# Rework of the last token tile in the closing FFN epilogue: where its sum and gain product are held, and when the previous tile is normalised

A Trainium2 kernel in raw Bass, reviewed for correctness before it was run.

## The reference

~~~python
import jax, jax.numpy as jnp
from jax import lax
import numpy as np
D_MODEL = 1024
BATCH = 1
SEQ = 1024
DEPTH = 1
HEAD_DIM = 64
Q_BLOCK = 128
CONV_WIDTH = 3
CONV_CH = 256
DSA_HEADS = 4
IDX_HEADS = 4
IDX_DIM = 64
DSA_TOPK_MAX = 256
FOX_HEADS = 4
SWA_HEADS = 4
SWA_KV_HEADS = 2
WINDOW = 128
N_BRANCH = 4
BRANCH_WIDTH = 256
D_FF = -(-8 * D_MODEL // (3 * 256)) * 256
RMS_EPS = 1e-6
N_MOD = 6
IN_SIZES = (
    CONV_CH, CONV_CH, CONV_CH,
    DSA_HEADS * HEAD_DIM, HEAD_DIM, HEAD_DIM,
    IDX_HEADS * IDX_DIM, IDX_DIM, IDX_HEADS,
    FOX_HEADS * HEAD_DIM, FOX_HEADS * HEAD_DIM, FOX_HEADS * HEAD_DIM, FOX_HEADS,
    SWA_HEADS * HEAD_DIM, SWA_KV_HEADS * HEAD_DIM, SWA_KV_HEADS * HEAD_DIM,
    N_BRANCH * D_MODEL,
)
IN_WIDTH = sum(IN_SIZES)
kernel_name = "hybrid_gated_parallel_mixers"
def _split(z, sizes):
    offs = [int(o) for o in np.cumsum(sizes)[:-1]]
    return jnp.split(z, offs, axis=-1)
def _alibi_slopes(n):
    return jnp.asarray(2.0 ** (-8.0 * np.arange(1, n + 1) / n), dtype=jnp.float32)
def _rmsnorm(x, g):
    xf = x.astype(jnp.float32)
    y = xf * lax.rsqrt(jnp.mean(xf * xf, axis=-1, keepdims=True) + RMS_EPS)
    return (y * g.astype(jnp.float32)).astype(x.dtype)
def _to_blocks(a, bsz, nb):
    return jnp.moveaxis(a.reshape(bsz, nb, Q_BLOCK, *a.shape[2:]), 1, 0)
def _short_conv(u, b_gate, c_gate, w_conv):
    z = c_gate * u
    kern = w_conv[:, None, :].astype(z.dtype)
    y = lax.conv_general_dilated(z, kern, window_strides=(1,), padding=[(CONV_WIDTH - 1, 0)],
                                 dimension_numbers=('NWC', 'WIO', 'NWC'),
                                 feature_group_count=z.shape[-1])
    return b_gate * y
def _dsa(q, k, v, qi, ki, wi, slopes):
    bsz, L = q.shape[:2]
    nb = L // Q_BLOCK
    topk = min(DSA_TOPK_MAX, L // 4)
    scale = HEAD_DIM ** -0.5
    key_pos = jnp.arange(L)
    def blk(args):
        qb, qib, wib, t0 = args
        qpos = t0 + jnp.arange(Q_BLOCK)
        s = jnp.einsum('bqhd,bkd->bqhk', qib, ki).astype(jnp.float32)
        score = jnp.einsum('bqh,bqhk->bqk', wib.astype(jnp.float32), jax.nn.relu(s))
        causal = key_pos[None, :] <= qpos[:, None]
        score = jnp.where(causal[None], score, -jnp.inf)
        _, idx = lax.top_k(score, topk)
        kg = jax.vmap(lambda kb, ib: kb[ib])(k, idx)
        vg = jax.vmap(lambda vb, ib: vb[ib])(v, idx)
        dist = qpos[None, :, None] - idx
        logits = jnp.einsum('bqhd,bqkd->bhqk', qb, kg).astype(jnp.float32) * scale
        logits = logits - slopes[None, :, None, None] * dist[:, None].astype(jnp.float32)
        logits = jnp.where((dist >= 0)[:, None], logits, -jnp.inf)
        p = jax.nn.softmax(logits, axis=-1).astype(vg.dtype)
        return jnp.einsum('bhqk,bqkd->bqhd', p, vg)
    out = lax.map(blk, (_to_blocks(q, bsz, nb), _to_blocks(qi, bsz, nb), _to_blocks(wi, bsz, nb),
                        jnp.arange(nb) * Q_BLOCK))
    return jnp.moveaxis(out, 0, 1).reshape(bsz, L, DSA_HEADS * HEAD_DIM)
def _fox(q, k, v, f_logit):
    bsz, L = q.shape[:2]
    nb = L // Q_BLOCK
    scale = HEAD_DIM ** -0.5
    F = jnp.cumsum(jax.nn.log_sigmoid(f_logit.astype(jnp.float32)), axis=1)
    Ft = jnp.moveaxis(F, 1, 2)
    Fq_blocks = jnp.moveaxis(Ft.reshape(bsz, FOX_HEADS, nb, Q_BLOCK), 2, 0)
    key_pos = jnp.arange(L)
    def blk(args):
        qb, Fq, t0 = args
        qpos = t0 + jnp.arange(Q_BLOCK)
        logits = (jnp.einsum('bqhd,bkhd->bhqk', qb, k).astype(jnp.float32) * scale
                  + Fq[..., None] - Ft[:, :, None, :])
        causal = key_pos[None, :] <= qpos[:, None]
        logits = jnp.where(causal, logits, -jnp.inf)
        p = jax.nn.softmax(logits, axis=-1).astype(v.dtype)
        return jnp.einsum('bhqk,bkhd->bqhd', p, v)
    out = lax.map(blk, (_to_blocks(q, bsz, nb), Fq_blocks, jnp.arange(nb) * Q_BLOCK))
    return jnp.moveaxis(out, 0, 1).reshape(bsz, L, FOX_HEADS * HEAD_DIM)
def _swa(q, k, v, sinks, slopes):
    bsz, L = q.shape[:2]
    nb = L // Q_BLOCK
    G = SWA_HEADS // SWA_KV_HEADS
    scale = HEAD_DIM ** -0.5
    qb = q.reshape(bsz, nb, Q_BLOCK, SWA_KV_HEADS, G, HEAD_DIM)
    def band(a):
        a = a.reshape(bsz, nb, Q_BLOCK, SWA_KV_HEADS, HEAD_DIM)
        prev = jnp.pad(a[:, :-1], ((0, 0), (1, 0), (0, 0), (0, 0), (0, 0)))
        return jnp.concatenate([prev, a], axis=2)
    kb, vb = band(k), band(v)
    logits = jnp.einsum('bnqhgd,bnshd->bnhgqs', qb, kb).astype(jnp.float32) * scale
    i = jnp.arange(Q_BLOCK)[:, None]
    j = jnp.arange(2 * Q_BLOCK)[None, :]
    dist = i - j + Q_BLOCK
    key_ok = (jnp.arange(nb)[:, None, None] * Q_BLOCK + j[None] - Q_BLOCK) >= 0
    valid = (dist >= 0)[None] & (dist < WINDOW)[None] & key_ok
    sl = slopes.reshape(SWA_KV_HEADS, G)
    logits = logits - sl[None, None, :, :, None, None] * dist.astype(jnp.float32)
    logits = jnp.where(valid[None, :, None, None], logits, -jnp.inf)
    sink = jnp.broadcast_to(sinks.astype(jnp.float32).reshape(SWA_KV_HEADS, G)[None, None, :, :, None, None],
                            logits.shape[:-1] + (1,))
    p = jax.nn.softmax(jnp.concatenate([logits, sink], axis=-1), axis=-1)[..., :-1].astype(vb.dtype)
    out = jnp.einsum('bnhgqs,bnshd->bnqhgd', p, vb)
    return out.reshape(bsz, L, SWA_HEADS * HEAD_DIM)
def _mixer(h, w_in, conv_w, fox_bias, swa_sinks, w_branch, w_o, swa_slopes, dsa_slopes):
    bsz, L, _ = h.shape
    z = h @ w_in
    (a_u, a_b, a_c, d_q, d_k, d_v, d_qi, d_ki, d_wi,
     f_q, f_k, f_v, f_f, s_q, s_k, s_v, g) = _split(z, IN_SIZES)
    heads = lambda t, n, dh: t.reshape(bsz, L, n, dh)
    y_a = _short_conv(a_u, a_b, a_c, conv_w)
    y_d = _dsa(heads(d_q, DSA_HEADS, HEAD_DIM), d_k, d_v, heads(d_qi, IDX_HEADS, IDX_DIM),
               d_ki, d_wi, dsa_slopes)
    y_f = _fox(heads(f_q, FOX_HEADS, HEAD_DIM), heads(f_k, FOX_HEADS, HEAD_DIM),
               heads(f_v, FOX_HEADS, HEAD_DIM), f_f + fox_bias)
    y_s = _swa(heads(s_q, SWA_HEADS, HEAD_DIM), heads(s_k, SWA_KV_HEADS, HEAD_DIM),
               heads(s_v, SWA_KV_HEADS, HEAD_DIM), swa_sinks, swa_slopes)
    ys = jnp.stack([y_a, y_d, y_f, y_s], axis=2)
    proj = jnp.einsum('blnc,ncd->blnd', ys, w_branch)
    gates = jax.nn.sigmoid(g.reshape(bsz, L, N_BRANCH, D_MODEL))
    return jnp.sum(gates * proj, axis=2) @ w_o
def setup_inputs(seed: int = 0) -> dict:
    key = jax.random.key(seed)
    ks = jax.random.split(key, 16)
    nrm = lambda k, shape, s: jax.random.normal(k, shape, jnp.float32) * s
    return {
        "x": nrm(ks[0], (BATCH, SEQ, D_MODEL), 1.0),
        "c": nrm(ks[1], (BATCH, D_MODEL), 1.0),
        "w_ada": nrm(ks[2], (DEPTH, D_MODEL, N_MOD * D_MODEL), 0.5 * D_MODEL ** -0.5),
        "b_ada": nrm(ks[3], (DEPTH, N_MOD * D_MODEL), 0.02),
        "norm_g": 1.0 + nrm(ks[4], (DEPTH, 4, D_MODEL), 0.05),
        "w_in": nrm(ks[5], (DEPTH, D_MODEL, IN_WIDTH), D_MODEL ** -0.5),
        "conv_w": nrm(ks[6], (DEPTH, CONV_WIDTH, CONV_CH), CONV_WIDTH ** -0.5),
        "fox_bias": 2.0 + nrm(ks[7], (DEPTH, FOX_HEADS), 0.5),
        "swa_sinks": nrm(ks[8], (DEPTH, SWA_HEADS), 0.5),
        "w_branch": nrm(ks[9], (DEPTH, N_BRANCH, BRANCH_WIDTH, D_MODEL), BRANCH_WIDTH ** -0.5),
        "w_o": nrm(ks[10], (DEPTH, D_MODEL, D_MODEL), D_MODEL ** -0.5),
        "w_gate": nrm(ks[11], (DEPTH, D_MODEL, D_FF), D_MODEL ** -0.5),
        "w_up": nrm(ks[12], (DEPTH, D_MODEL, D_FF), D_MODEL ** -0.5),
        "w_down": nrm(ks[13], (DEPTH, D_FF, D_MODEL), D_FF ** -0.5),
    }
def reference(x, c, w_ada, b_ada, norm_g, w_in, conv_w, fox_bias, swa_sinks, w_branch, w_o,
              w_gate, w_up, w_down):
    slopes = _alibi_slopes(SWA_HEADS + DSA_HEADS)
    swa_slopes, dsa_slopes = slopes[:SWA_HEADS], slopes[SWA_HEADS:]
    for l in range(DEPTH):
        mod = jax.nn.silu(c) @ w_ada[l] + b_ada[l]
        sh1, sc1, g1, sh2, sc2, g2 = [m[:, None, :] for m in jnp.split(mod, N_MOD, axis=-1)]
        h = _rmsnorm(x, norm_g[l, 0]) * (1.0 + sc1) + sh1
        y = _mixer(h, w_in[l], conv_w[l], fox_bias[l], swa_sinks[l], w_branch[l], w_o[l],
                   swa_slopes, dsa_slopes)
        x = x + g1 * _rmsnorm(y, norm_g[l, 1])
        h = _rmsnorm(x, norm_g[l, 2]) * (1.0 + sc2) + sh2
        y = (jax.nn.silu(h @ w_gate[l]) * (h @ w_up[l])) @ w_down[l]
        x = x + g2 * _rmsnorm(y, norm_g[l, 3])
    return x
_drawn_inputs = setup_inputs
def setup_inputs(seed=0):
    import zlib
    import numpy as np
    out = dict(_drawn_inputs(seed))
    spreads = {}
    factors = {'fox_bias': 2.905, 'swa_sinks': 8.0}
    for name, (base, spread) in spreads.items():
        noise = np.random.default_rng([zlib.crc32(name.encode()), seed]).standard_normal(out[name].shape)
        drawn = base * np.exp(spread * noise) if base else spread * noise
        out[name] = __import__('jax').numpy.asarray(drawn.astype(out[name].dtype))
    for name, factor in factors.items():
        out[name] = (out[name] * factor).astype(out[name].dtype)
    return out
~~~

## The kernel before

This version failed with a data race:

~~~text
PsumBankConflict: PSUM bank conflict (core 0): Activation READ(ps) and the earlier DVE READ(ps) both use PSUM bank 7, partitions 0-31, and nothing orders them: the earlier instruction is DVE instruction #1569 and engine Activation is only synchronized with DVE instructions through #1568. Two engines may not access one 2048-byte PSUM bank within the same 32-partition quadrant at the same time, reads included and whether or not their bytes overlap (here partitions 0-127 on DVE and 0-127 on Activation): the bank is one single-ported RAM per partition and the hardware does not arbitrate. On trn2 the NEFF runs to completion and NRT reports TRAINIUM_NC_ERROR_TYPE_PSUM_COLLISION (NRT_EXEC_COMPLETED_WITH_ERR, code 1004), a colliding read can return corrupted data and a colliding Activation or DVE write is mostly dropped; measured for every pairing of a PE write, an Activation read or write and a DVE read or write in one block, clean across quadrants and across banks. Order the two with a semaphore wait, or put them on different banks. (neuron-cc's scheduler fences such pairs, in a pass concourse does not run; Tile serializes the accesses to each PSUM bank.)
Prior Instruction I-10637 : DVE TensorTensor wait:S[s_yf]>=176 out=[dt.float32@region_a_set+7680:[[8192, 128], [1, 512]]] in=[dt.float32@ps_set+3584:[[4096, 128], [1, 512]], dt.float32@region_c_set+1536:[[2048, 128], [1, 512]]] op=AluOpType.mult  update:S[s_y_gain]++1
[cut]
~~~

Parts that the change does not touch are left out, as marked.

~~~python
from contextlib import ExitStack, contextmanager
import concourse.bass as bass
from concourse import mybir
F32 = mybir.dt.float32
F32R = mybir.dt.float32r
BF16 = mybir.dt.bfloat16
ALU = mybir.AluOpType
ACT = mybir.ActivationFunctionType
P = 128
D = 1024
L = 1024
KT = D // P
TT = L // P
HALF = 512
HD = 64
HEADS = 4
BW = 256
BT = BW // P
FF = -(-8 * D // (3 * 256)) * 256
FT = FF // P
FG = FT // 2
TOPK = min(256, L // 4)
KB0 = TOPK // P
WINDOW = 128
EPS = 1e-6
SCORE_ROUNDS, SWA_ROUNDS = 3, (5, 7)
BIG = 1e30
TAKEN = -3e38
VD, VF, VS, VWI, VFF = 0, 64, 320, 448, 452
VN = 456
T_IDX, T_CONV, T_FOX, T_SWA, T_AFS = 0, 3, 9, 13, 16
T_DSA = T_AFS + 3 * KT - 1
T_LAST = T_DSA + 2
T_GD = T_LAST + 1
T_WO = T_GD + KT
T_FFN = T_WO + KT
GT = (KT + BT) * P
PIECES = (0, 3, 1, 5, 2, 4)
SLOTS = 6
OPERANDS, STEPS = 18, 14
STEP_BANK = (0, 1, 0, 1, 2, 3, 1)
STEP_NEW = (True, True, False, False, True, True, True)
WO_BANK = (0, 2, 4, 6, 2, 0, 4, 6)
NORM_BANK = (0, 4, 6, 2, 0, 2, 4, 6)
WO_TOGETHER = 3
FFN_FIRST = (0, 1, 3, 5, 2, 4)
ADA_LATE = [(chunk, k) for k in range(KT) for chunk in (2, 3, 4)] + [(2, KT)] + [(5, k) for k in range(KT + 1)]
ADA_G1, ADA_ALL = 2 * KT + 3 * KT + 1, 2 * KT + 4 * KT + 2
ADA_CUT = (0, 4, 8, 12, 16, 20, 25, 29, 34)
U_FOX, U_SWA, U_DSA = 0, HEADS * TT, HEADS * TT + TT
O_FOX, O_SWA, O_DSA = 0, 2 * TT, 3 * TT
O_END = O_DSA + 2 * TT
MIX0 = 1
UNSHIFTED = 6
SIDE_BLOCK = 5
SIDE_ROUNDS = {(0, 1): 2, (1, 0): 2, (2, 0): 2, (2, 1): 2, (3, 0): 1}
FILL = {3: (1, 2, 2, 2, 3, 2), 2: (1, 1, 1, 1, 0, 1), 0: (0,) * 6}
# ... lines 58 to 76 left out
def build(nc, x, w_z, w_v, w_gates, w_o, w_ffn, w_ada, cols, rows, per_head, consts, window_bias, distance, out):
    with ExitStack() as ctx:
        def sb(name, shape, dt=F32):
            return ctx.enter_context(nc.sbuf_tensor(name, shape, dt))
        def sem(name):
            return ctx.enter_context(nc.semaphore(name))
# ... lines 83 to 105 left out
        root = sb("root", [P, 3 * TT])
        rstd = sb("rstd", [P, 3 * TT])
        diag = sb("diag", [P, 2, P])
        top8 = sb("top8", [P, TT - KB0, 8])
# ... lines 110 to 123 left out
        slot_c = nc.alloc_sbuf_tensor_at("slot_c", [P, L], F32R, offset=region_c_at)
        h_f = nc.alloc_sbuf_tensor_at("h_f", [P, 2, KT, L], F32, offset=h_t_at)
        w_f = nc.alloc_sbuf_tensor_at("w_f", [P, 4 * GT], F32, offset=w_t_at)
        y_f = nc.alloc_sbuf_tensor_at("y_f", [P, 2, 2, BT, L], F32, offset=y_t_at)
        ya_back = nc.alloc_sbuf_tensor_at("ya_back", [P, BT, L], F32, offset=y_t_at + BT * L * 4)
        ps = ctx.enter_context(nc.psum_tensor("ps", [P, 8, HALF], F32))
        ya_dram = nc.dram_tensor("ya_dram", (P, BT, L), F32, kind="Internal").ap()
        key_dram = nc.dram_tensor("key_dram", (HD, 2, L), F32, kind="Internal").ap()
        mix_dram = nc.dram_tensor("mix_dram", (P, KT, L), F32, kind="Internal").ap()
        x1_dram = nc.dram_tensor("x1_dram", (P, TT, D), F32, kind="Internal").ap()
# ... lines 134 to 155 left out
        ada_sum2 = region_b[:, TT * VN:TT * VN + 4 * D].rearrange("p (c n) -> p c n", c=4)
        x1 = region_b[:, :].rearrange("p (t n) -> p t n", t=8)
        ada_sum1 = region_c[:, :].rearrange("p (c n) -> p c n", c=2)
        forget = ada_sum1
# ... lines 160 to 162 left out
        far = region_c[:, L:2 * L]
        g_row = [region_c[:, 0:L], region_c[:, L:2 * L]]
        h_tmp = region_d[:, :]
        sig = region_d[:, 0:HALF]
# ... lines 167 to 174 left out
        vw_hi, vw_lo = (v.rearrange("p (k n) -> p k n", k=KT) for v in (vw_hi_flat, vw_lo_flat))
        vw_part = [slice(2 * i * VN, 2 * (i + 1) * VN) for i in range(4)]
        ys = [vw[:, i * L:(i + 1) * L] for i in range(8)]
        lo_c, lo_d = [region_c[:, i * L:(i + 1) * L] for i in range(2)], region_d[:, :]
        stacks = {T_IDX: ("q", (ys[0], ys[1]), (lo_c[0], lo_c[0])),
                  T_IDX + 1: ("q", (ys[2], ys[3]), (lo_c[1], lo_c[1])),
                  T_IDX + 2: ("keys of two", (ys[4], ys[6]), (ys[5], ys[7])),
                  T_FOX: ("q", (stack_a[:, 0], stack_a[:, 1]), (lo_d, lo_d)),
                  T_FOX + 1: ("q", (stack_a[:, 3], ys[0]), (lo_d, lo_d)),
                  T_FOX + 2: ("k", (ys[5], ys[7]), (stack_a[:, 2], stack_a[:, 2])),
                  T_FOX + 3: ("k", (ys[1], ys[2]), (ys[3], ys[3])),
                  T_DSA: ("q", (ys[4], ys[5]), (lo_c[0], lo_c[0])),
                  T_DSA + 1: ("q", (ys[6], ys[7]), (lo_c[0], lo_c[0]))}
        idx_keys = (ys[4], ys[4]), (ys[5], ys[5])
        dsa_keys = (stack_a[:, 1], stack_a[:, 1]), (stack_a[:, 2], stack_a[:, 2])
        fox_keys = [(stacks[T_FOX + 2 + i][1], (stacks[T_FOX + 2 + i][2][0], odd_lo[:, :])) for i in range(2)]
        stack_order = sorted(stacks)
        wo_at = [(ys[k], ys[k + 1]) for k in (4, 6, 0, 2)] + [(wide_a[:, 2 * k], wide_a[:, 2 * k + 1]) for k in range(4)]
        waste = w_t[:, :, :, D:GT]
        w_flat = w_t[:, :, :, :].rearrange("p a b n -> p (a b n)")
        slot_of = [w_flat[:, n * L:(n + 1) * L] for n in range(SLOTS - 1)] + [slot_c[:, :]]
        slot_hi, slot_lo = [s[:, 0:HALF] for s in slot_of], [s[:, HALF:L] for s in slot_of]
        slot_f = [w_f[:, n * L + HALF:(n + 1) * L] for n in range(SLOTS - 1)] + [region_c[:, HALF:L]]
        raw_at = [raw[:, 0, 0:D], raw[:, 1, 0:D], region_d[:, :]]
        def h_block(kh, half):
            at = (slice(None), slice(4 * kh, 4 * kh + 4), slice(half * HALF, (half + 1) * HALF))
            return (h_hi[at], h_lo[at]), (h_hi[at].bitcast(F32), h_lo[at].bitcast(F32))
        (b11, b11_f), (b12, b12_f), (b21, b21_f), (b22, b22_f) = (h_block(kh, half) for kh in (0, 1) for half in (0, 1))
        wide_f = region_b[:, :].rearrange("p (a c n) -> p a c n", a=4, c=4)
        t3, t2 = (wide_b[:, 0], wide_b[:, 1]), (wide_b[:, 2], wide_b[:, 3])
        t3_f, t2_f = (wide_f[:, 0], wide_f[:, 1]), (wide_f[:, 2], wide_f[:, 3])
        t1, t1_f = b12, tuple(h_f[:, a, 0:4, HALF:L] for a in range(2))
        t4, t4_f = (tuple(y[:, 1, a].rearrange("p b (c n) -> p (b c) n", c=2) for a in range(2)) for y in (y_t, y_f))
        step_moving = (b11, t2, b21, t3, t4, t1, b22)
        t_of, t_f_of = {1: t1, 2: t2, 3: t3, 4: t4}, {1: t1_f, 2: t2_f, 3: t3_f, 4: t4_f}
        def last_pair(t):
            return ps[:, 2 * (t % 4):2 * (t % 4) + 2, :].rearrange("p a n -> p (a n)")
        def down_order(q, last=False):
            return (q % 2, q // 2) if last else (q // 4 % 2, q // TT * 4 + q % 4)
        act_hi, act_lo = y_f[:, 0, 0], y_f[:, 0, 1]
        def quarter(a, f, half):
            return a[:, f, half * HALF:(half + 1) * HALF]
        LATE = ((0, 0), (1, 0), (1, 1), (0, 1))
        PAIR = ((0, 1), (2, 0))
        def operand(n):
            if n >= 14:
                return raw_at[1 + (n - 14) % 2][:, (n - 14) // 2 * HALF:(n - 14) // 2 * HALF + HALF]
            g, s = n // 7, n % 7
            a, b = PAIR[g]
            if s == 1:
                return slot_f[n % SLOTS]
            src = raw_at[b if s in (4, 5) else a]
            return src[:, HALF:L] if s in (2, 4, 6) else src[:, 0:HALF]
        def count(i, per, k, ahead=0):
            return i * per + (per * (ahead - 1) + k)
        def made(i, n, ahead=0):
            return count(i, OPERANDS, 4 + n + 1, ahead)
        rows_of = [slice(0, HD), slice(HD, P)]
        def again(n):
            return n % KT, slice(0, HALF) if n < KT else slice(HALF, UNSHIFTED * P)
        def lo_halves(T):
            return 2 * sum(t < T for t in stack_order)
        s_pack = sem("s_pack")
        s_rows = sem("s_rows")
        s_xt = [sem(f"s_xt{t}") for t in range(TT)]
        s_ada = [sem(f"s_ada{i}") for i in range(3)]
        s_ada_used = sem("s_ada_used")
        s_raw = [sem("s_raw0"), sem("s_raw1")]
        s_rawv = [sem(f"s_rawv{i}") for i in range(4)]
        s_scale_in = [sem(f"s_scale_in{k}") for k in range(KT)]
        s_shift_in = [sem(f"s_shift_in{k}") for k in range(KT)]
        s_shift_wide = sem("s_shift_wide")
        s_value_row = sem("s_value_row")
        s_values = sem("s_values")
        s_again_sum = sem("s_again_sum")
        s_again_hi = sem("s_again_hi")
        s_again = sem("s_again")
        s_w_hi = sem("s_w_hi")
        s_w_lo = sem("s_w_lo")
# ... lines 254 to 341 left out
        s_y = sem("s_y")
        s_yf = sem("s_yf")
        s_zero = sem("s_zero")
        s_yroot = sem("s_yroot")
        s_y_norm = sem("s_y_norm")
        s_y_gain = sem("s_y_gain")
        s_final = sem("s_final")
        s_final_last = sem("s_final_last")
# ... lines 350 to 382 left out
        def narrow(u):
            return units[u][0] != "swa" and units[u][1] < HALF // P
        def turned_ps(u):
            if narrow(u):
# ... lines 387 to 432 left out
        def _(sp):
# ... lines 434 to 436 left out
            def ada_load(n, chunk, k):
                if n >= 3:
                    sp.wait_ge(s_ada_used, 2 * KT + n - 2)
                src = w_ada[chunk, k] if k < KT else rows[chunk // 3:chunk // 3 + 1, :].partition_broadcast(P)
                sp.dma_start(ada_raw[n % 3], src).then_inc(s_ada[n % 3], 16)
            def tile_load(T, src, i=0, step=0):
                if T >= 2:
                    sp.wait_ge(s_w_lo, T - 1 + i * step)
                sp.dma_start(raw[:, T % 2, 0:src.shape[-1]], src).then_inc(s_raw[T % 2], 16)
            def x_load(t):
                sp.dma_start(xs[:, t], x[t * P:(t + 1) * P, :]).then_inc(s_xt[t], 16)
            x_load(0)
            for k in range(KT):
                sp.dma_start(h_f[:, 0, k], w_ada[1, k]).then_inc(s_scale_in[k], 16)
            x_load(1)
            for part, s in zip(vw_part, s_rawv):
# ... lines 453 to 504 left out
            for row in range(2):
                sp.dma_start(g_row[row], rows[2 + row:3 + row, :].partition_broadcast(P)).then_inc(s_rows, 16)
            for k in range(KT):
                for late in range(ADA_CUT[k], ADA_CUT[k + 1]):
                    ada_load(late, *ADA_LATE[late])
                T = T_GD + 2 + k
# ... lines 511 to 515 left out
            for t in range(TT):
                sp.dma_start(x1[:, t], x[t * P:(t + 1) * P, :]).then_inc(s_xt[t], 16)
            for j, m in enumerate(FFN_FIRST):
                if j == 4:
                    for t in range(TT):
                        sp.wait_ge(s_x1, t + 1)
                        sp.dma_start(x1_dram[:, t, :], x1[:, t]).then_inc(s_x1_out, 16)
                tile_load(T_FFN + j, w_ffn[m])
            def piece_load(i, p, ahead=0):
# ... lines 525 to 547 left out
            for j, step in ((1, 9), (0, 11)):
                sp.wait_ge(s_step, count(FG - 1, STEPS, step))
                for t in range(4 * j, 4 * j + 4):
                    sp.dma_start(x1[:, t], x1_dram[:, t, :]).then_inc(s_x1_in[j], 16)
            for t in range(TT - 1):
                sp.wait_ge(s_final, t + 1)
                sp.dma_start(out[t * P:(t + 1) * P, :], x1[:, t]).then_inc(s_out, 16)
            for half in range(2):
                c = slice(half * HALF, (half + 1) * HALF)
                sp.wait_ge(s_final_last, half + 1)
                sp.dma_start(out[(TT - 1) * P:TT * P, c], x1[:, TT - 1, c]).then_inc(s_out, 16)
            sp.wait_ge(s_out, 16 * (TT + 1))
        @block.tensor
        def _(pe):
# ... lines 562 to 979 left out
            def first_down():
                for q in range(2 * TT):
# ... lines 982 to 987 left out
                    if q >= 4:
                        pe.wait_ge(s_yf, q - 3)
                    down_product(4 + q % 4, t, c)
            def step(i, g, s):
                n = 7 * g + s
                pe.wait_ge(s_slot_lo, made(i, n))
                if STEP_NEW[s] and s < 6:
                    pe.wait_ge(s_yf, count(i, 2 * TT, TT + 4 * g + STEP_BANK[s] + 1))
                if s == 2:
                    pe.wait_ge(s_first, count(i, 2, g + 1))
# ... lines 998 to 1010 left out
            def ffn_group(i, last):
# ... lines 1012 to 1014 left out
                for q in range(2 * TT):
# ... lines 1016 to 1025 left out
                    if q >= TT and not last:
                        pe.wait_ge(s_yf, i * 16 + (q - 7))
                    if q >= TT and last and c == 0:
                        pe.wait_ge(s_y_norm, t - 3)
# ... lines 1030 to 1051 left out
        def _(act):
# ... lines 1053 to 1099 left out
            def first_h(piece):
# ... lines 1101 to 1106 left out
                act.activation(h_hi[:, 2 * piece:2 * piece + 2, 0:P],
                               h_tmp[:, 2 * piece * P:2 * (piece + 1) * P].rearrange("p (k n) -> p k n", k=2),
                               ACT.Copy).then_inc(s_h0_hi_act, 1)
            def square_sum(src, col, squares):
                order.then_wait(act.activation(squares, src, ACT.Square, accum_out=stat[:, col:col + 1]))
            def banks(b):
                return ps[:, b:b + 2, :].rearrange("p a n -> p (a n)")
# ... lines 1114 to 1242 left out
            def wo_hi(k):
                T = T_WO + k
# ... lines 1245 to 1254 left out
            def gate_pairs_begun(T0, m0, n=KT // 2, second=0):
                if not second:
                    split_hi(T0 + 1, n=GT)
                gate_tile(T0, m0, bank=4)
# ... lines 1259 to 1287 left out
            def first_split(j):
                T = T_FFN + j
# ... lines 1290 to 1294 left out
            def o_root(t):
                act.wait_ge(s_z, 2 * (T_WO + t + 1))
                square_sum(o_banks(t).rearrange("p a (b n) -> p a b n", b=2), TT + t, waste)
                roots(TT + t, TT + t + 1, s_oroot)
            def x1_root(t):
                act.wait_ge(s_x1, t + 1)
                square_sum(x1[:, t].rearrange("p (a b n) -> p a b n", a=2, b=2), 2 * TT + t, waste)
                roots(2 * TT + t, 2 * TT + t + 1, s_root)
            def second_h(t):
# ... lines 1304 to 1325 left out
            def slot_free(i, n, ahead=0):
                if isinstance(i, int) and i + ahead == 1 and n < 2:
                    act.wait_ge(s_z, 2 * T_FFN + 6)
                elif n < 2:
# ... lines 1330 to 1336 left out
            def slot_split(i, n, ahead=0):
# ... lines 1338 to 1342 left out
                if n in (14, 15):
                    act.wait_ge(s_piece[n - 13], count(i, 32, 32, ahead))
                if n < 14 and n % 7 in (1, 3, 5, 6):
                    act.wait_ge(s_combined, count(i, 10, n // 7 * 5 + {1: 2, 3: 1, 5: 3, 6: 5}[n % 7], ahead))
                act.activation(slot_hi[n % SLOTS], operand(n), ACT.Copy).then_inc(s_slot_hi, 1)
# ... lines 1348 to 1362 left out
            def ffn_group(i, last):
# ... lines 1364 to 1380 left out
                a_hi(i, 1)
                if not last:
                    slot_split(i, 0, 1)
                a_hi(i, 2)
                a_hi(i, 3)
                if not last:
                    for n in range(1, SLOTS):
                        slot_split(i, n, 1)
# ... lines 1389 to 1395 left out
            def first_a_hi(n):
                act.wait_ge(s_a, n + 1)
                act.activation(y_hi(0)[:, n % 2, n // 2 * HALF:(n // 2 + 1) * HALF], act2[n % 2],
                               ACT.Copy).then_inc(s_a_hi, 1)
            def first_down_split(n):
                c, f = (n - 14) // 2, n % 2
                T = T_FFN + 4 + f
                act.wait_ge(s_raw[T % 2], 16 * (T // 2 + 1))
                act.wait_ge(s_z, 2 * T_FFN + 6)
                if n == 17:
                    act.wait_ge(s_x1, TT)
                act.activation(slot_hi[n % SLOTS], raw[:, T % 2, c * HALF:(c + 1) * HALF], ACT.Copy) \
                   .then_inc(s_slot_hi, 1)
            def t_hi(T):
                act.wait_ge(s_t_sum, t_place[T])
                act.activation(t_of[T][0], t_f_of[T][1], ACT.Copy).then_inc(s_t_hi, 1)
            first_silu(0)
            first_a_hi(0)
            t_hi(3)
            first_silu(1)
            t_hi(2)
            first_a_hi(1)
            t_hi(4)
            first_silu(2)
            first_a_hi(2)
            for n in range(14, 18):
                first_down_split(n)
            first_silu(3)
            first_a_hi(3)
            slot_split(1, 0)
            slot_split(1, 1)
            t_hi(1)
            for n in range(2, SLOTS):
                slot_split(1, n)
            with act.Fori(1, FG - 1) as i:
                ffn_group(i, False)
            ffn_group(FG - 1, True)
            for t in range(TT):
                act.wait_ge(s_yf, 16 * (FG - 1) + 2 * (t + 1))
                square_sum(last_pair(t), t, h_f[:, 0, t % 2])
                roots(t, t + 1, s_yroot)
        @block.gpsimd
        def _(pool):
            order = Order(pool, pool_order)
            pool.memset(eps[:, :], EPS).then_inc(s_mix, 1)
            def split_lo(T, i=0, step=0, n=None):
                n = n or width(T)
                pool.wait_ge(s_w_hi, T + 1 + i * step)
                pool.tensor_tensor(w_t[:, T % 2, 1, 0:n], raw[:, T % 2, 0:n],
                                   w_t[:, T % 2, 0, 0:n].bitcast(F32), ALU.subtract).then_inc(s_w_lo, 1)
            def h_lo_part(v):
                pool.wait_ge(s_h_hi, v - 1)
                t, kh = (v // 2) % TT, v % 2
                at = (slice(None), slice(4 * kh, 4 * kh + 4), slice(t * P, (t + 1) * P))
                pool.tensor_tensor(h_lo[at], h_tmp[:, kh * HALF:(kh + 1) * HALF].rearrange("p (k n) -> p k n", k=4),
                                   h_hi[at].bitcast(F32), ALU.subtract).then_inc(s_h, 1)
            for piece in range(4):
                pool.wait_ge(s_h0_hi_act if piece >= 2 else s_h0_hi, piece % 2 + 1)
                at = (slice(None), slice(2 * piece, 2 * piece + 2), slice(0, P))
                pool.tensor_tensor(h_lo[at], h_tmp[:, 2 * piece * P:2 * (piece + 1) * P]
                                   .rearrange("p (k n) -> p k n", k=2), h_hi[at].bitcast(F32),
                                   ALU.subtract).then_inc(s_h if piece % 2 else s_h0_lo, 1)
            for t in range(1, TT):
                h_lo_part(2 * t)
                h_lo_part(2 * t + 1)
            split_lo(0)
            def stack_moves(T):
                kind, hi, lo = stacks[T]
                if kind == "k":
                    pool.wait_ge(s_zf, 2 * T + 2)
                    moves = [(hi[i], hi[i], i) for i in range(2)]
                else:
                    pool.wait_ge(s_z_lo, lo_halves(T) + 2)
                    moves = [(hi[0], lo[0], 0), (hi[1], lo[1], 1)] if kind == "q" else [(p, p, 0) for p in (hi[0], lo[0])]
                for dst, src, i in moves:
                    pool.dma_start(dst[rows_of[1 - i]], src[rows_of[i]]).then_inc(s_moved[T], 16)
            def lo_moves(pair):
                T = T_FOX + 2 + pair
                lo = stacks[T][2][0]
# ... lines 1475 to 1490 left out
            def gate_tile(T, dt, first, i=0):
                for half in range(2):
# ... lines 1493 to 1495 left out
                    if first:
                        pool.tensor_tensor(mix, sig, prj, ALU.mult).then_inc(s_mix, 1)
                    else:
                        order.then_wait(pool.tensor_tensor(sig, sig, prj, ALU.mult))
                        pool.tensor_tensor(mix, mix, sig, ALU.add).then_inc(s_mix, 1)
            def gate_pairs(T0, first, n=KT // 2):
# ... lines 1502 to 1505 left out
            def wo_lo(k):
                T = T_WO + k
# ... lines 1508 to 1557 left out
            def first_split_lo(j):
                T = T_FFN + j
# ... lines 1560 to 1572 left out
            def slot_free(i, n, ahead=0):
                if isinstance(i, int) and i + ahead == 1 and n < 2:
                    pool.wait_ge(s_z, 2 * T_FFN + 6)
                elif n < 2:
# ... lines 1577 to 1617 left out
            def ffn_group(i, last):
# ... lines 1619 to 1626 left out
                for n in range(13, OPERANDS):
                    slot_rest(i, n)
                if not last:
                    next_operands(i, 1)
            def first_a_lo(n):
# ... lines 1632 to 1649 left out
            for t in range(TT - 1):
                pool.wait_ge(s_y_norm, t + 1)
                pool.tensor_tensor(x1[:, t], x1[:, t], z[:, t], ALU.add).then_inc(s_final, 1)
        @block.vector
        def _(dve):
# ... lines 1655 to 1657 left out
            order.mark(dve.tensor_copy(tri_b[:, :], tri))
            def weighted(dst, src, k):
                s = silu_c[:, k:k + 1] if k < KT else 1.0 / P
                if k == 0:
                    return dve.tensor_scalar(dst, src, s, None, ALU.mult)
                return dve.scalar_tensor_tensor(dst, src, s, dst, ALU.mult, ALU.add)
            def ada(late, k, dst):
# ... lines 1665 to 1669 left out
            def scale_sum(k):
                dve.wait_ge(s_scale_in[k], 16)
                if k:
                    dve.wait_ge(s_ada_used, k)
                weighted(ada_sum1[:, 1], h_f[:, 0, k], k).then_inc(s_ada_used, 2 if k == KT - 2 else 1)
            def shift_sum(k):
                dve.wait_ge(s_shift_in[k], 16)
# ... lines 1677 to 1679 left out
            def normed_x(t):
                dve.wait_ge(s_root, t + 1)
                order.then_wait(dve.reciprocal(rstd[:, t:t + 1], root[:, t:t + 1]))
                dve.tensor_scalar(xs[:, t], xs[:, t], rstd[:, t:t + 1], None, ALU.mult).then_inc(s_norm, 1)
            dve.wait_ge(s_silu, 1)
            order.mark(dve.memset(mod_col[:, 0, :], 0.0))
# ... lines 1686 to 1702 left out
            order.then_wait(dve.tensor_tensor(mod_col[:, 1, :], ps[:, 5, 0:KT], bias_col[1], ALU.add))
            dve.scalar_tensor_tensor(mod_col[:, 1, :], mod_col[:, 1, :], 1.0, g0_col, ALU.add, ALU.mult).then_inc(s_mod, 1)
            dve.wait_ge(s_mod, 2)
            def make_diag(t, col):
# ... lines 1707 to 1829 left out
            for c in range(BT):
                dve.wait_ge(s_zf, 2 * (T_CONV + 2 * c + 2))
                dve.tensor_tensor(conv_z[:, 2:L + 2], z[:, 2 * c], z[:, 2 * c + 1], ALU.mult).then_inc(s_prod, 1)
                dve.wait_ge(s_prod, c + 1)
                order.wait()
                order.then_wait(dve.tensor_scalar(pt[c], conv_z[:, 0:L], conv_w[:, c, 0:1], None, ALU.mult))
                for k in (1, 2):
                    order.then_wait(dve.scalar_tensor_tensor(pt[c], conv_z[:, k:L + k], conv_w[:, c, k:k + 1],
                                                             pt[c], ALU.mult, ALU.add))
            for c in range(BT):
                dve.wait_ge(s_zf, 2 * (T_CONV + 5 + c))
                dve.tensor_tensor(pt[c], pt[c], z[:, 2 * c], ALU.mult).then_inc(s_conv, 1)
                if c == 0:
                    top_k([SIDE_BLOCK], 2)
# ... lines 1844 to 1881 left out
            def group_norm(u):
# ... lines 1883 to 1890 left out
                order.then_wait(dve.tensor_copy(dst, turned))
                dve.tensor_tensor(dst, over_den, dst, ALU.mult).then_inc(s_y_raw, 1)
            def group_lo(u):
                kind, b, h = units[u]
# ... lines 1895 to 1902 left out
            def biased(u):
# ... lines 1904 to 1910 left out
                if kind == "swa":
# ... lines 1912 to 1920 left out
                    order.then_wait(dve.tensor_tensor(mx[:, s, :], mx[:, s, :], sinks, ALU.max))
                    order.then_wait(dve.tensor_scalar(neg[:, s, :], mx[:, s, :], -1.0, None, ALU.mult))
                    dve.tensor_tensor(sink_e[:, u % 4, :], sinks, neg[:, s, :], ALU.add).then_inc(s_neg, 1)
                    return
# ... lines 1925 to 1931 left out
            def attention(u0, n):
# ... lines 1933 to 1937 left out
                for u in range(u0, end):
                    if dsa and units[u][2] == 1 and units[u][1]:
                        dsa_bias(units[u][1] - 1)
                    if u > u0:
# ... lines 1942 to 1960 left out
            for T in range(T_FOX, T_SWA):
                for half in range(2):
                    stack_lo_half(T, half)
                    if T == T_FOX + 1 and half:
                        forget_sums(0)
                    elif (T - T_FOX, half) in SIDE_ROUNDS:
# ... lines 1967 to 1977 left out
            for b in range(KB0, TT):
                order.mark(dve.tensor_scalar(sc_at[b], sc_at[b], TAKEN / 2, -BIG, ALU.is_gt, ALU.mult))
            order.wait()
            dve.wait_ge(s_table, 48)
# ... lines 1982 to 1986 left out
            def g_rows(j):
                dve.wait_ge(s_row_sums, j + 1)
                sums = ps[:, 4 + 2 * j:6 + 2 * j, :].rearrange("p a n -> p (a n)")
                dve.tensor_tensor(g_row[j], sums, g_row[j], ALU.mult).then_inc(s_g_row, 1)
            g_rows(0)
            dve.wait_ge(s_mod, 5)
# ... lines 1993 to 1998 left out
            def residual(t):
                dve.wait_ge(s_oroot, t + 1)
                dve.wait_ge(s_xt[t], 32)
                c, o = TT + t, o_banks(t).rearrange("p a n -> p (a n)")
                order.then_wait(dve.reciprocal(rstd[:, c:c + 1], root[:, c:c + 1]))
                order.then_wait(dve.scalar_tensor_tensor(o, o, rstd[:, c:c + 1], g_row[0], ALU.mult, ALU.mult))
                dve.tensor_tensor(x1[:, t], o, x1[:, t], ALU.add).then_inc(s_x1, 1)
            def second_norm(t):
                dve.wait_ge(s_root, TT + t + 1)
                c = 2 * TT + t
                order.then_wait(dve.reciprocal(rstd[:, c:c + 1], root[:, c:c + 1]))
                make_diag(t, c)
            residual(0)
# ... lines 2012 to 2022 left out
            def first_product(n):
                dve.wait_ge(s_silu2, n + 1)
                dve.wait_ge(s_z, 2 * T_FFN + 2 * n + 2)
                dve.tensor_tensor(act2[n % 2], ps[:, 2 + n % 2, :], act2[n % 2], ALU.mult).then_inc(s_a, 1)
            def t_sum(T):
                o_hi, o_lo = t_f_of[T]
# ... lines 2029 to 2048 left out
            def first_out(q):
                c, t = down_order(q)
                dve.wait_ge(s_y, q + 1)
                dve.tensor_copy(z[:, t, c * HALF:(c + 1) * HALF], ps[:, 4 + q % 4, :]).then_inc(s_yf, 1)
            dve.wait_ge(s_h, 4 * TT)
            dve.wait_ge(s_x1_out, 16 * TT)
# ... lines 2055 to 2065 left out
            for q in range(2 * TT):
# ... lines 2067 to 2075 left out
                elif q == 10:
                    t_rest(1)
            def y_norm(t):
                dve.wait_ge(s_yroot, t + 1)
                order.then_wait(dve.reciprocal(rstd[:, t:t + 1], root[:, t:t + 1]))
                dve.scalar_tensor_tensor(z[:, t], last_pair(t), rstd[:, t:t + 1], g_row[1], ALU.mult, ALU.mult) \
                   .then_inc(s_y_norm, 1)
            def sums(i, g, s):
# ... lines 2084 to 2087 left out
                def done(k):
                    dve.wait_ge(s_u, count(i, 12, base + k))
                def add(dst, src, bank):
                    dve.tensor_tensor(dst, ps[:, 4 * g + bank, :], src, ALU.add).then_inc(s_u, 1)
                ready(s)
                if s == 2:
# ... lines 2094 to 2105 left out
                else:
                    done(5)
                    add(upper, upper, 1)
            def product(i, v):
                f, half = LATE[v]
                at = quarter(act_lo, f, half)
                dve.wait_ge(s_silu3, count(i, 4, v + 1))
                if v == 0:
                    dve.wait_ge(s_step, count(i, STEPS, 10))
                    src = ps[:, 4, :]
                else:
                    dve.wait_ge(s_u, count(i, 12, 6 + {1: 3, 2: 4, 3: 6}[v]))
                    src = at
                dve.tensor_tensor(at, src, quarter(act_hi, f, half), ALU.mult).then_inc(s_act, 1)
            def a_rest(i, v):
                dve.wait_ge(s_act_hi, count(i, 4, v + 1))
                dve.tensor_tensor(quarter(y_lo(0), *LATE[v]), quarter(act_lo, *LATE[v]),
                                  quarter(y_hi(0), *LATE[v]).bitcast(F32), ALU.subtract).then_inc(s_act_lo, 1)
            def ffn_group(i, last):
                for s in (2, 4, 5, 6, 7):
                    sums(i, 0, s)
                sums(i, 1, 2)
                product(i, 0)
                sums(i, 1, 4)
                a_rest(i, 0)
                sums(i, 1, 5)
                product(i, 1)
                a_rest(i, 1)
                sums(i, 1, 6)
                product(i, 2)
                a_rest(i, 2)
                sums(i, 1, 7)
                product(i, 3)
                a_rest(i, 3)
                for q in range(2 * TT):
                    c, t = down_order(q, last)
                    so_far = z[:, t, c * HALF:(c + 1) * HALF]
                    src = ps[:, q % 8, :]
                    dve.wait_ge(s_y, i * 16 + (q + 1))
                    dve.tensor_tensor(src if last else so_far, src, so_far, ALU.add).then_inc(s_yf, 1)
                    if last and t == TT - 1:
                        dve.wait_ge(s_yf, i * 16 + (q + 1))
                        dve.tensor_tensor(so_far, src, g_row[1][:, c * HALF:(c + 1) * HALF], ALU.mult).then_inc(s_y_gain, 1)
                    if last and c and t >= 1:
                        y_norm(t - 1)
            with dve.Fori(1, FG - 1) as i:
                ffn_group(i, False)
            ffn_group(FG - 1, True)
            dve.wait_ge(s_yroot, TT)
            order.then_wait(dve.reciprocal(rstd[:, TT - 1:TT], root[:, TT - 1:TT]))
            dve.wait_ge(s_y_gain, 2)
            dve.wait_ge(s_x1_in[1], 64)
            for half in range(2):
                c = slice(half * HALF, (half + 1) * HALF)
                dve.scalar_tensor_tensor(x1[:, TT - 1, c], z[:, TT - 1, c], rstd[:, TT - 1:TT], x1[:, TT - 1, c],
                                         ALU.mult, ALU.add).then_inc(s_final_last, 1)
def _host():
    import numpy as np
    i, j = np.arange(P)[:, None], np.arange(P)[None, :]
    f = np.float32
    consts = np.stack([(i == j).astype(f), np.where(j <= i, 0, -BIG).astype(f), (i <= j).astype(f),
                       np.ones((P, P), f), -np.ones((P, P), f)], 1)
    j = np.arange(2 * P)[None, :]
    dist = i - j + P
    window = np.stack([np.where((dist >= 0) & (dist < WINDOW), -(2.0 ** -(h + 1)) * dist, -BIG)
                       for h in range(HEADS)], 1).astype(f).reshape(P, HEADS * 2 * P)
    distance = -(i + (L - P) - np.arange(L)[None, :]).astype(f)
    return consts, window, distance
def kernel(x, c, w_ada, b_ada, norm_g, w_in, conv_w, fox_bias, swa_sinks, w_branch, w_o, w_gate, w_up, w_down):
    import numpy as np
    import concourse.bacc as bacc
    from concourse.bass_utils import run_bass_kernel_spmd
    x, c, w_ada, b_ada, norm_g, w_in, conv_w, fox_bias, swa_sinks, w_branch, w_o, w_gate, w_up, w_down = (
        np.asarray(a) for a in (x, c, w_ada, b_ada, norm_g, w_in, conv_w, fox_bias, swa_sinks, w_branch, w_o,
                                w_gate, w_up, w_down))
    w_in, w_ada, b_ada, norm_g = w_in[0], w_ada[0], b_ada[0], norm_g[0]
    w_branch, w_o, w_gate, w_up, w_down = w_branch[0], w_o[0], w_gate[0], w_up[0], w_down[0]
    sizes = [256, 256, 256, 256, 64, 64, 256, 64, 4, 256, 256, 256, 4, 256, 128, 128, 4 * D]
    at = [sum(sizes[:i]) for i in range(len(sizes))]
    a_u, a_b, a_c, d_q, d_k, d_v, d_qi, d_ki, d_wi, f_q, f_k, f_v, f_f, s_q, s_k, s_v, g = at
    def span(a, n=P):
        return list(range(a, a + n))
    def tile(w, columns):
        return w[:, columns].reshape(-1, P, len(columns)).transpose(1, 0, 2).reshape(P, -1)
    z_cols = [span(d_qi), span(d_qi + P), span(d_ki, HD) + span(d_k, HD)]
    for ch in range(2):
        z_cols += [span(a_c + ch * P), span(a_u + ch * P)]
    z_cols += [span(a_b), span(a_b + P)]
    z_cols += [span(f_q), span(f_q + P), span(f_k), span(f_k + P)]
    z_cols += [span(s_q + t * HD, HD) + span(s_q + (t + 2) * HD, HD) for t in range(2)] + [span(s_k)]
    z_cols += [span(d_q), span(d_q + P)]
    w_z = np.stack([tile(w_in, cc) for cc in z_cols])
    w_v = tile(w_in, span(d_v, 64) + span(f_v, 256) + span(s_v, 128) + span(d_wi, 4) + span(f_f, 4))
    gates = []
# ... lines 2200 to 2226 left out
    for name, a in feeds.items():
        a = np.ascontiguousarray(a)
        arrays[f"in_{name}"] = a
        args[name] = nc.dram_tensor(f"in_{name}", a.shape, mybir.dt.from_np(a.dtype), kind="ExternalInput").ap()
    args["out"] = nc.dram_tensor("out", (L, D), F32, kind="ExternalOutput").ap()
# ... lines 2232 to 2235 left out
~~~

## The change

The last tile's down-projection sum now goes into `z` in SBUF rather than back into PSUM. ScalarE squares it from `z`, and VectorE multiplies it by the gain row from `z` at the same time, without sharing a PSUM bank. The gain product goes into a free part of the h buffer, named `y_gained`, so that the sum stays intact for the square. The normalisation of tile 6 moves between the two halves of tile 7, so that less work is left after the last matmul.

~~~diff
--- before.py
+++ after.py
@@ -210,8 +210,9 @@
         def last_pair(t):
             return ps[:, 2 * (t % 4):2 * (t % 4) + 2, :].rearrange("p a n -> p (a n)")
         def down_order(q, last=False):
             return (q % 2, q // 2) if last else (q // 4 % 2, q // TT * 4 + q % 4)
+        y_gained = h_f[:, 0, 2]
         act_hi, act_lo = y_f[:, 0, 0], y_f[:, 0, 1]
         def quarter(a, f, half):
             return a[:, f, half * HALF:(half + 1) * HALF]
         LATE = ((0, 0), (1, 0), (1, 1), (0, 1))
@@ -1431,9 +1432,9 @@
                 ffn_group(i, False)
             ffn_group(FG - 1, True)
             for t in range(TT):
                 act.wait_ge(s_yf, 16 * (FG - 1) + 2 * (t + 1))
-                square_sum(last_pair(t), t, h_f[:, 0, t % 2])
+                square_sum(last_pair(t) if t < TT - 1 else z[:, t], t, h_f[:, 0, t % 2])
                 roots(t, t + 1, s_yroot)
         @block.gpsimd
         def _(pool):
             order = Order(pool, pool_order)
@@ -2141,13 +2142,17 @@
                     c, t = down_order(q, last)
                     so_far = z[:, t, c * HALF:(c + 1) * HALF]
                     src = ps[:, q % 8, :]
                     dve.wait_ge(s_y, i * 16 + (q + 1))
-                    dve.tensor_tensor(src if last else so_far, src, so_far, ALU.add).then_inc(s_yf, 1)
-                    if last and t == TT - 1:
+                    final = last and t == TT - 1
+                    dve.tensor_tensor(src if last and not final else so_far, src, so_far, ALU.add).then_inc(s_yf, 1)
+                    if final:
                         dve.wait_ge(s_yf, i * 16 + (q + 1))
-                        dve.tensor_tensor(so_far, src, g_row[1][:, c * HALF:(c + 1) * HALF], ALU.mult).then_inc(s_y_gain, 1)
-                    if last and c and t >= 1:
+                        dve.tensor_tensor(y_gained[:, c * HALF:(c + 1) * HALF], so_far,
+                                          g_row[1][:, c * HALF:(c + 1) * HALF], ALU.mult).then_inc(s_y_gain, 1)
+                    if last and c and 1 <= t < TT - 1:
+                        y_norm(t - 1)
+                    if final and c == 0:
                         y_norm(t - 1)
             with dve.Fori(1, FG - 1) as i:
                 ffn_group(i, False)
             ffn_group(FG - 1, True)
@@ -2156,9 +2161,9 @@
             dve.wait_ge(s_y_gain, 2)
             dve.wait_ge(s_x1_in[1], 64)
             for half in range(2):
                 c = slice(half * HALF, (half + 1) * HALF)
-                dve.scalar_tensor_tensor(x1[:, TT - 1, c], z[:, TT - 1, c], rstd[:, TT - 1:TT], x1[:, TT - 1, c],
+                dve.scalar_tensor_tensor(x1[:, TT - 1, c], y_gained[:, c], rstd[:, TT - 1:TT], x1[:, TT - 1, c],
                                          ALU.mult, ALU.add).then_inc(s_final_last, 1)
 def _host():
     import numpy as np
     i, j = np.arange(P)[:, None], np.arange(P)[None, :]
~~~

## The check

The check is the build for the chip, then a run in the instruction-level simulator with its race detector on. The run must end, and the outputs must be finite and agree with the reference within bounds. The ways it can end:

A. it passes
B. a data race: two accesses to the same memory (SBUF, PSUM or DRAM) that nothing orders, a PSUM bank conflict among them
C. a semaphore race: a wait that different increments can meet, or an increment or clear that is not ordered with a wait and can change what the wait sees
D. deadlock or hang: instructions wait on each other for ever, whether the build finds the cycle, the simulator stops, or the run times out
E. NaN or inf turns up in an output or on the way
F. wrong values: finite, but they differ from the reference by more than the check allows
G. a read of memory that was never written or still holds another tile's data, or an access out of bounds
H. the build refuses the kernel: no space, an operand or instruction that the hardware rules do not allow, or a check of the builder such as low-precision accumulation
I. the chip stops the program with an error

## The review, before the run

**PSUM banks 6 and 7, the reported conflict.** In the last group `down_order` gives c = q % 2 and t = q // 2, so tile 7 is q = 14 and 15 in banks 6 and 7. The add now writes `so_far`, because `src if last and not final else so_far` picks `z` when `final` holds. The product reads `so_far` and `g_row[1]`, both in SBUF. ScalarE reads `last_pair(t) if t < TT - 1 else z[:, t]`. After tile 3's normalisation, the only accesses to banks 6 and 7 are PE's writes and the two VectorE adds, each behind `dve.wait_ge(s_y, ...)`. The PSUM skill page counts read against read in one bank and quadrant as a collision, and that pair is gone.

**Banks 4 and 5, moved `y_norm(6)`.** It now runs at q = 14, after the first gain product. It waits for `s_yroot >= 7`. ScalarE reaches that after `s_yf >= 16*(FG-1) + 14`, which q = 13 has already supplied, so there is no cycle. ScalarE's read of banks 4 and 5 precedes the increment waited on. PE may be writing bank 7 meanwhile, which is a different bank. PE's q = 15 does not wait on this step.

**Reuse of banks by PE.** Tile 7 waits for `s_y_norm >= t - 3 = 4`, which is `y_norm(3)`, issued at q = 9. This is unchanged.

**Counts.**
- `y_norm` runs for tiles 0 to 5 at q = 3, 5, ..., 13 and for tile 6 at q = 14. That is seven increments in order, and Pool waits for 1 to 7.
- `s_yf` still rises once per q. Its base is 16 from the first group plus 16*(FG-2) from the loop, or 16*(FG-1). ScalarE's last wait is base + 16.
- `s_y_gain` rises twice and is waited on at 2.
- `s_out` takes 7 + 2 DMAs and is waited on at 16*9.
- In the `Fori` body `last` is False, so `final` is False and the old accumulation into `z` remains.

**`z[:, 7]`.** VectorE writes each half and waits on its own `s_yf` before the product reads it. ScalarE waits for both halves. After that there are only reads, and nothing overwrites the tile. The earlier in-place product would have destroyed the sum, and the new destination avoids that.

**`y_gained = h_f[:, 0, 2]`, the place deserving the least trust.** These bytes alias h_hi at k = 2. The left half lies in `b11` and the right half in `b12`, which also holds `t1`.
- PE reads them in the steps of the last group. PE issues those before the down products, and VectorE has waited for `s_y` of q = 14 or 15.
- ScalarE's `t_hi(1)` wrote the right half long before. VectorE has since waited for ScalarE's `s_act_hi`, and for `s_yroot >= 6` at q = 13.
- Pool's earlier work is ordered through the operand semaphores that PE waits on.
- ScalarE's scratch is `h_f[:, 0, t % 2]`, indices 0 and 1 only, so it is disjoint. That scratch lies in the same blocks and was already written in this phase.
- An unseen late user of k = 2 alone would break this, but the visible block structure treats k = 0 to 3 alike.

**Final update.** It reads `y_gained` after `s_y_gain >= 2`, `rstd` after `order.then_wait`, and `x1` after `s_x1_in[1] >= 64`, which is four loads of 16. SP sends each half after `s_final_last`.

**Shapes, dtypes and numerics.** `h_f[:, 0, 2]` is [128, 1024] fp32. `z[:, 7]` has the same size as the flattened bank pair. The tool message shows `z` as float32 in region_a with 8192 elements per partition. The result is x1 + (z·g)·rstd, which is the reference formula. The square sum takes the same fp32 values as before.

**Remaining doubt.** The code after the old failure point was not shown to have run, and the accuracy of the hi/lo split and of the top-k choice rests on omitted lines.

A 87%, B 5%, C 1%, D 1%, E 0.5%, F 4%, G 0.5%, H 0.5%, I 0.5%

Forecast: A

## The result

The version passed the check. It also gave the right result on a Trainium2 chip.

## Why

**The pair that failed.** The earlier run decides this part. FF is 2816, so FT is 22, FG is 11 and `16 * (FG - 1)` is 160. The reported product waited for `s_yf >= 176` and read `ps` at element 3584, which is 7 × 512, so bank 7. ScalarE's square of tile 7 waited for 160 + 16 = 176 as well, and read banks 6 and 7. One increment released both reads, and nothing put one before the other.

In the new version neither reader is in PSUM. The add of tile 7 writes `so_far`, the product reads `so_far`, and the square reads `z[:, t]`. The two may still overlap, but neither writes `z[:, 7]`: the product writes `y_gained` and the square writes other places in SBUF. Changing only the square's source, and leaving the product on `src`, would have needed the sum in both places.

**The sum in `z[:, 7]`.** The product now goes to `y_gained`. Had it stayed in place, its left half would have been overwritten before the add of q = 15 raised `s_yf` to 176. ScalarE would then have squared gained values in that half, in good order and with no race. In the right half the overwrite and the square would both have been released at 176, which is a race. Neither variant was run.

**Read after write on VectorE.** The product reads what the add has just written. `dve.wait_ge(s_yf, i * 16 + (q + 1))` stands between them. The Trainium skill's page "VectorE: DVE Perf Modes" says that such a read without a wait can be stale on trn2, so this line matters.

**The place of `y_gained`.** `h_f[:, 0, 2]` is 1024 fp32 per partition, and ScalarE's scratch `h_f[:, 0, t % 2]` uses indices 0 and 1. Index 1 would have met the square of tile 7. Index 0 would have met the square of tile 6, released at 174, while the product of q = 14 needs only 175 and comes before `y_norm(6)` in VectorE's program. Both would have been unordered (not run).

The bytes also belong to `b11`, `b12` and, through `b12`, `t1`. Some of their last users are in omitted lines, so the exact ordering of each cannot be quoted. The race detector reported no unordered access to them in the passing run.

**The moved `y_norm(6)`.** At q = 14 it waits for `s_yroot >= 7`. ScalarE's tile 6 needs `s_yf >= 174`, which the add of q = 13 gives earlier in VectorE's own program, so the wait can be met. Asking for tile 7 at that place would have hung: its square needs 176, and the add that gives 176 comes later in VectorE's order.

The condition `1 <= t < TT - 1` keeps the call from running twice. Without the upper bound, q = 15 would have written `z[:, 6]` again while Pool, released by `s_y_norm >= 7`, might be reading it (not run).

**Bank reuse.** PE waits for `s_y_norm >= t - 3` when `c == 0`. For tile 7 this is 4, reached by `y_norm(3)` at q = 9. The move of `y_norm(6)` does not touch it.

**The end.** The final update waits for `s_y_gain >= 2`, one increment from each half, then for the four x1 loads with `s_x1_in[1] >= 64`. It computes x1 + (sum · gain) · rstd, as the reference does.

**Not settled.** The evidence does not show whether moving `y_norm(6)` was needed for correctness or only shortens the tail. With the sum of tile 7 in SBUF, its old place also looks safe, but that was not run.

## On a chip

A right result on a chip does not by itself prove the banks safe: the Trainium skill's page "PSUM — Partial Sum Buffer" says colliding reads near the edge of the overlap can be wrong without an error, so the detector's clean run is the stronger evidence on ordering. The chip run closes the question of values for the runs made; nothing shown tells how fast the version is.

## The review in hindsight

The forecast was right. The deciding step was the account of banks 6 and 7: it took tile 7 as q = 14 and 15, followed the add, the product and the square to their new operands, and concluded that "that pair is gone". The step on `z[:, 7]` was as important, since it saw that "The earlier in-place product would have destroyed the sum".

The review put its least trust in `y_gained`, which is where a new overlap could have come in, and separated it from the scratch by index. It could have leaned on the earlier failure more. That run had got as far as the product of q = 15, by which point ScalarE's squares were already writing scratch in the same blocks of `h_f`. The message's 176 also agrees with the `s_yf` base of `16*(FG-1)`, or 160, that the review derived. Nothing shown contradicts a step, though some rest on omitted lines.

## What to carry to other kernels

When a PSUM bank conflict is repaired by moving data to SBUF, follow every reader and writer of the old bank, and then ask whether the new place is overwritten before its last reader. Compare the wait values of the two engines: two waits on the same count are released together and order nothing between them. For a borrowed buffer, list the scratch indices in use at that time. When a step is moved within a loop, count its increments again and check that its wait can be met from earlier work.
